# A change to a kernel

A Trainium2 kernel in raw Bass. Each change is traced through the code before it is run; then its result is given, and at the end why.

## The inputs

From the reference program:

~~~python
D_MODEL = 1024
BATCH = 1
SEQ = 256
DEPTH = 2
N_MIXERS = 2
N_META = 16
Q_BLOCK = 128
SB_HEADS = 16
SB_HEAD_DIM = D_MODEL // SB_HEADS
DIFF_HEAD_DIM = 64
DIFF_HEADS = D_MODEL // (2 * DIFF_HEAD_DIM)
ROPE_THETA = 10000.0
D_FF = 2816
N_EXPERTS = 8
TOP_K = 2
D_FF_EXPERT = 3584
NORM_EPS = 1e-6
N_SB = (DEPTH + 1) // 2
N_DIFF = DEPTH // 2
N_DENSE = (DEPTH + 1) // 2
N_MOE = DEPTH // 2
kernel_name = "hybrid_stickbreaking_diffattn_moe"
_drawn_inputs = setup_inputs
def setup_inputs(seed: int = 0) -> dict:
    key = jax.random.key(seed)
    ks = jax.random.split(key, 20)
    f32 = jnp.float32
    def w(k, shape, fan_in):
        return jax.random.normal(k, shape, f32) * (fan_in ** -0.5)
    return {
        "x": jax.random.normal(ks[0], (BATCH, SEQ, D_MODEL), f32),
        "meta_tokens": jax.random.normal(ks[1], (N_META, D_MODEL), f32),
        "norm_gains": 1.0 + 0.05 * jax.random.normal(ks[2], (DEPTH, 2, D_MODEL), f32),
        "sb_w_qkv": w(ks[3], (N_SB, D_MODEL, 3 * D_MODEL), D_MODEL),
        "sb_w_o": w(ks[4], (N_SB, D_MODEL, D_MODEL), D_MODEL),
        "diff_w_qkv": w(ks[5], (N_DIFF, D_MODEL, 3 * D_MODEL), D_MODEL),
        "diff_w_o": w(ks[6], (N_DIFF, D_MODEL, D_MODEL), D_MODEL),
        "diff_subln": 1.0 + 0.05 * jax.random.normal(ks[7], (N_DIFF, 2 * DIFF_HEAD_DIM), f32),
        "diff_lambda_q1": 0.1 * jax.random.normal(ks[8], (N_DIFF, DIFF_HEAD_DIM), f32),
        "diff_lambda_k1": 0.1 * jax.random.normal(ks[9], (N_DIFF, DIFF_HEAD_DIM), f32),
        "diff_lambda_q2": 0.1 * jax.random.normal(ks[10], (N_DIFF, DIFF_HEAD_DIM), f32),
        "diff_lambda_k2": 0.1 * jax.random.normal(ks[11], (N_DIFF, DIFF_HEAD_DIM), f32),
        "ffn_w_gate": w(ks[12], (N_DENSE, D_MODEL, D_FF), D_MODEL),
        "ffn_w_up": w(ks[13], (N_DENSE, D_MODEL, D_FF), D_MODEL),
        "ffn_w_down": w(ks[14], (N_DENSE, D_FF, D_MODEL), D_FF),
        "moe_router": w(ks[15], (N_MOE, D_MODEL, N_EXPERTS), D_MODEL),
        "moe_w_gate": w(ks[16], (N_MOE, N_EXPERTS, D_MODEL, D_FF_EXPERT), D_MODEL),
        "moe_w_up": w(ks[17], (N_MOE, N_EXPERTS, D_MODEL, D_FF_EXPERT), D_MODEL),
        "moe_w_down": w(ks[18], (N_MOE, N_EXPERTS, D_FF_EXPERT, D_MODEL), D_FF_EXPERT),
        "final_norm": 1.0 + 0.05 * jax.random.normal(ks[19], (D_MODEL,), f32),
    }
def setup_inputs(seed=0):
    import zlib
    import numpy as np
    out = dict(_drawn_inputs(seed))
    spreads = {}
    factors = {'diff_lambda_k1': 8.0, 'diff_lambda_q2': 8.0}
    for name, (base, spread) in spreads.items():
        noise = np.random.default_rng([zlib.crc32(name.encode()), seed]).standard_normal(out[name].shape)
        drawn = base * np.exp(spread * noise) if base else spread * noise
        out[name] = __import__('jax').numpy.asarray(drawn.astype(out[name].dtype))
    for name, factor in factors.items():
        out[name] = (out[name] * factor).astype(out[name].dtype)
    return out
~~~

## The kernel

This version passes the check below. Parts that the changes do not touch are left out, as marked.

~~~python
import math
from contextlib import ExitStack
import numpy as np
import concourse.bass as bass
from concourse import mybir
F32 = mybir.dt.float32
F32R = mybir.dt.float32r
I32 = mybir.dt.int32
ALU = mybir.AluOpType
ACT = mybir.ActivationFunctionType
AX_X = mybir.AxisListType.X
P = 128
D = 1024
KD = D // P
META = 16
SEQ = 256
L = META + SEQ
HD = 64
SB_HEADS = D // HD
DIFF_HEADS = D // (2 * HD)
FF = 2816
NF = FF // P
E = 8
FE = 3584
EPS = 1e-6
LAMBDA_INIT = 0.8 - 0.6 * math.exp(-0.3)
SCALE = HD ** -0.5
MASKED = -1e30
CHUNK = 4096
WIDE = CHUNK // KD
HALF = WIDE // P * P
QT = SEQ // P
BANK = 512
# ... lines 34 to 36 left out
KEY_TILES = (KT0, KT1, KT2)
SCW = KT1[1] + KT1[2]
DIAG = KT2[2] + P
PAIRS = SB_HEADS // 2
SCORES = (2, 4)
PV_BANK, VT_BANK = 6, 7
C_SB_QKV = 0
C_SB_O = PAIRS
C_UP = C_SB_O + 2
N_UP = -(-FF // WIDE)
C_DOWN = C_UP + 2 * N_UP
N_DOWN = -(-NF // 4)
C_D_QKV = C_DOWN + N_DOWN
C_D_O = C_D_QKV + 6
C_MOE = C_D_O + 2
FC = FE // WIDE
CPU = 3 * FC
PIECES = CPU + 1
MAX_UNITS = E + 3
SUMS = (4, 7, 5, 6)
O_BANKS = (0, 1, 2, 3, VT_BANK, SCORES[1], SCORES[1] + 1, PV_BANK)
BACKS = (4, 5, 6, 7, 1, 2, 3, 4)
LOG_EXP = "natural_log_exp_and_others"
SILU = "silu_and_others"
TOKENS0 = (0, P, 2 * P)
TOKENS1 = (0, META, META + P)
def tile_rows(firsts, t):
    return (firsts + (L,))[t + 1] - firsts[t]
def up_tiles(i):
    return min(4, NF - 4 * i)
def constants():
    r = np.arange(P)
    ident = np.eye(P, dtype=np.float32)
    from_here = (r[:, None] >= r[None, :]).astype(np.float32)
    ones = np.ones((P, P), np.float32)
    before = (r[:, None] < r[None, :]).astype(np.float32)
# ... lines 73 to 82 left out
    desc = np.broadcast_to(np.arange(E, 0, -1, dtype=np.float32), (P, E))
    return {
        "c_base": np.concatenate([ident, ones], 1),
        "c_stick": np.concatenate([-from_here, -ones, ident, strict[:, 0:KT2[2]], strict], 1).astype(np.float32),
        "c_diff": np.concatenate([causal_bias, swap, cos, sin], 1).astype(np.float32),
        "c_route": np.concatenate([before, slots, desc, E - desc], 1).astype(np.float32),
    }
def build(nc, x, meta, gains, sb_qkv, sb_o, d_qkv, d_o, subln, lq1, lk1, lq2, lk2,
          ffn_gate, ffn_up, ffn_down, router, moe_gate, moe_up, moe_down, final_norm,
          c_base, c_stick, c_diff, c_route, out):
    ctx = ExitStack()
    with ctx:
        def sb(name, shape, dt=F32, where=ctx):
            return where.enter_context(nc.sbuf_tensor(name, shape, dt))
        def sem(name):
            return ctx.enter_context(nc.semaphore(name))
        ps = ctx.enter_context(nc.psum_tensor("ps", [P, 8, BANK], F32))
# ... lines 100 to 102 left out
        hT = sb("hT", [P, KD, L])
        xn = sb("xn", [P, KD * L])
        base = sb("base", [P, 2 * P])
        ident, ones = (base[:, i * P:(i + 1) * P] for i in range(2))
# ... lines 107 to 111 left out
        small = sb("small", [P, 20])
        neg_lam = sb("neg_lam", [P, 1])
        gsub = sb("gsub", [P, 1])
        rcon = sb("rcon", [P, 2 * P + 2 * E])
        wr = sb("wr", [P, KD, E])
        xn3 = xn[:].rearrange("p (k t) -> p k t", t=L)
        nd = DIFF_HEADS * SEQ
        def phase(make):
            with ExitStack() as own:
                return make(own)
        def parts(own):
            return (sb("xh", [P, KD * L + P - META], F32R, where=own),
                    sb("xl", [P, KD * L + P - META], F32R, where=own))
        def heads1(own):
            return {"probs": sb("probs", [P, 2, 4, L], where=own), "wT": sb("wT", [P, 2, 3 * P + SEQ], where=own),
                    "sq": sb("head_sq", [P, 2, SEQ], where=own), "o": sb("head_o", [P, 2, SEQ], where=own)}
        def layer0(own):
            b = {"vec_rows": sb("vec_rows", [48, P], where=own), "q": sb("q0", [P, 2, L], where=own),
                 "stick": sb("stick", [P, 3 * P + DIAG], F32R, where=own),
# ... lines 131 to 140 left out
            return b
        def feed_forward(own):
            return {"ah": sb("ah", [P, NF, L], F32R, where=own), "al": sb("al", [P, NF, L], F32R, where=own)}
        def layer1(own):
            return {"q": sb("q1", [P, nd], where=own), "k": sb("k1", [P, KD * L], where=own),
                    "v": sb("v1", [P, 3, D], where=own),
                    "oh": sb("oh1", [P, nd], F32R, where=own), "ol": sb("ol1", [P, nd], F32R, where=own),
                    "con": sb("con", [P, L + P + 2 * L], where=own), "stat": sb("stat", [P, 2, 16], where=own)}
        def experts(own):
            b = {}
            for name, shape in (("tok", [P, QT, D]), ("acc", [P, QT, D]), ("pick", [P, QT, P]), ("pay", [P, QT, P]),
                                ("payT", [P, SEQ]), ("sil", [P, BANK]), ("act", [P, BANK]), ("y", [P, D]),
                                ("r", [P, 10, QT, E]),
                                ("one", [P, 8, QT]), ("pos", [P, QT, 12]), ("gate", [P, QT, 12]),
                                ("over", [P, 20, E]), ("unit_f", [P, 16])):
                b[name] = sb(name, shape, where=own)
            for name, width in (("gh", KD * P), ("gl", KD * P), ("eah", BANK), ("eal", BANK)):
                b[name] = sb(name, [P, width], F32R, where=own)
            b["unit_i"] = sb("unit_i", [1, 16], I32, where=own)
            return b
        xh, xl = phase(parts)
        h1 = phase(heads1)
        sq3 = phase(lambda own: sb("sq3", [P, 4 * BANK], where=own))
        sb("overlay", [P, 2 * (KD * L + P - META)])
        b0, bf, b1, bm = phase(layer0), phase(feed_forward), phase(layer1), phase(experts)
        tokens_in, vec_rows = b0["tokens"], b0["vec_rows"]
# ... lines 167 to 171 left out
        wh_used, w_used = sem("wh_used"), sem("w_used")
# ... lines 173 to 196 left out
        logit_done, back_done, back_ev = sem("logit_done"), sem("back_done"), sem("back_ev")
        gap_ready, gap_exp, sel_ready, pos_done, routed = sem("gap_ready"), sem("gap_exp"), sem("sel_ready"), sem("pos_done"), sem("routed")
        tok_squared, tok_summed, rsT_scaled, acc_ev = sem("tok_squared"), sem("tok_summed"), sem("rsT_scaled"), sem("acc_ev")
        pick_ready, gathered, gh_ready, gl_ready = sem("pick_ready"), sem("gathered"), sem("gh_ready"), sem("gl_ready")
        esil_ready, eprod_ready = sem("esil_ready"), sem("eprod_ready")
        eT_done, eah_ready, eal_ready = sem("eT_done"), sem("eah_ready"), sem("eal_ready")
        pay_ready, payT_done, payT_ev = sem("pay_ready"), sem("payT_done"), sem("payT_ev")
        y_ev, sc_done, acc_done = sem("y_ev"), sem("sc_done"), sem("acc_done")
        fin_sq, fin_root, fin_ready = sem("fin_sq"), sem("fin_root"), sem("fin_ready")
        def cols(w, i):
            return w[:, WIDE * i:min(WIDE * (i + 1), w.shape[1])].rearrange("(k p) n -> p k n", p=P)
        def rows(w, i):
            return w[WIDE * i:min(WIDE * (i + 1), w.shape[0]), :].rearrange("(k p) n -> p k n", p=P)
        by_pair = sb_qkv[0].rearrange("(k p) (s g n) -> g s p k n", p=P, s=3, n=P)
        sources = [by_pair[i] for i in range(PAIRS)] + [cols(sb_o[0], i) for i in range(2)]
        for i in range(N_UP):
# ... lines 213 to 224 left out
        def piece(p):
            if p < CPU - 1:
                return (C_MOE + p) % 3, 0, CHUNK
            return (C_MOE + CPU - 1) % 3, (p - CPU + 1) * (CHUNK // 2), CHUNK // 2
        def landed(c):
            own = c // 3 + 1
            return 16 * (own + 2 * min(own, (PAIRS + 2 - c % 3) // 3))
        def raw_f(w):
            return w.bitcast(F32)
        def await_tile(eng, done, before, c, m, tiles):
            if m == tiles - 1:
                eng.wait_ge(w_used, c + 1)
            else:
                eng.wait_ge(done, before + m + 1)
        def tile_signal(ins, done, m, tiles):
            ins.then_inc(w_used if m == tiles - 1 else done, 1)
        block = ctx.enter_context(nc.Block())
        @block.sync
        def _(sp):
            sp.dma_start(base[:], c_base).then_inc(base_in, 16)
            sp.dma_start(tokens_in[0:META, 0, :], meta).then_inc(x_in, 16)
            sp.dma_start(tokens_in[META:P, 0, :], x[0, 0:P - META]).then_inc(x_in, 16)
            sp.dma_start(tokens_in[:, 1, :], x[0, P - META:2 * P - META]).then_inc(x_in, 16)
            sp.dma_start(tokens_in[0:META, 2, :], x[0, 2 * P - META:SEQ]).then_inc(x_in, 16)
            sp.wait_ge(vec_in, 96)
            for c, src in enumerate(sources):
                if c >= 3:
                    sp.wait_ge(wl_ready, c - 2)
                dst = raw[:, c % 3, 0:size[c]]
                if c < C_SB_O:
                    dst = dst.rearrange("p (k s n) -> p k s n", s=3, n=P)
                    for part_ in range(3):
                        sp.dma_start(dst[:, :, part_], src[part_]).then_inc(raw_landed[c % 3], 16)
                else:
                    dst = dst.rearrange("p (k n) -> p k n", n=src.shape[2])
                    sp.dma_start(dst, src).then_inc(raw_landed[c % 3], 16)
            def load_unit(u, e, first=False):
                for j, (kind, i) in enumerate(unit_chunks):
                    slot = (C_MOE + j) % 3
                    sp.wait_ge(wl_ready, u * PIECES + C_MOE + j - (2 if first or j >= 2 else 3))
                    w = weights_of[kind]
                    if kind == "d":
                        src = w[bass.ds(e * FE + WIDE * i, WIDE), :]
                    else:
                        src = w[bass.ds(e * D, D), WIDE * i:WIDE * (i + 1)]
                    src = src.rearrange("(k p) n -> p k n", p=P)
                    dst = raw[:, slot, :].rearrange("p (k n) -> p k n", n=src.shape[2])
                    sp.dma_start(dst, src).then_inc(raw_landed[slot], 16)
            load_unit(0, 0, first=True)
            with sp.Fori(1, E) as u:
                load_unit(u, u)
            sp.wait_ge(routed, 1)
            units = sp.value_load(bm["unit_i"][0:1, 15:16], min_val=E, max_val=MAX_UNITS)
            with sp.If(units > E):
                with sp.Fori(E, units) as u:
                    e = sp.value_load(bm["unit_i"][0:1, bass.ds(u, 1)], min_val=0, max_val=E - 1)
                    load_unit(u, e)
            for t in range(QT):
                sp.wait_ge(fin_ready, t + 1)
                sp.dma_start(out[0, t * P:(t + 1) * P], bm["tok"][:, t, :]).then_inc(stores, 16)
            sp.wait_ge(stores, 16 * QT)
        @block.gpsimd
        def _(pool):
            pool.dma_start(soft_row[:, 0:3 * P + DIAG], c_stick).then_inc(stick_in, 16)
            pool.dma_start(rcon[:], c_route).then_inc(route_in, 16)
            pool.dma_start(wr[:], router[0].rearrange("(k p) e -> p k e", p=P)).then_inc(route_in, 16)
            pool.wait_ge(w_used, C_D_QKV)
            pool.dma_start(b1["con"][:], c_diff).then_inc(diff_in, 16)
            pool.wait_ge(logit_done, 1)
            pool.wait_ge(back_done, 8)
            pool.dma_start(xn[:, 0:D], final_norm[None, :].to_broadcast([P, D])).then_inc(gain_in, 16)
        @block.scalar
        def _(act):
            def split_high(c):
                act.wait_ge(raw_landed[c % 3], landed(c))
                if c >= 2:
                    act.wait_ge(wh_used, c - 1)
                    act.wait_ge(wl_ready, c - 1)
                n = size[c]
                act.copy(wh[:, c % 2, 0:n], raw[:, c % 3, 0:n]).then_inc(wh_ready, 1)
            def a_step(ins):
                act_steps[0] += 1
                ins.then_inc(act_step, 1)
                act.wait_ge(act_step, act_steps[0])
            act_steps = [0]
            def gained_high(n, k):
                act.activation(xh[:, k * L:(k + 1) * L], hT[:, k, :], ACT.Identity,
                               scale=vecs[:, n * KD + k:n * KD + k + 1]).then_inc(xh_ready, 1)
            def square(n, k):
                act.activation(xn3[:, k, :], hT[:, k, :], ACT.Square).then_inc(squared, 1)
            def root(n):
                act.wait_ge(summed, n + 1)
                a_step(act.activation(var[:], ps[:, 7, 0:L], ACT.Identity, bias=eps[:, 0:1], scale=1.0 / D))
                a_step(act.activation(rs[:], var[:], ACT.Ln))
                act.activation(rs[:], rs[:], ACT.Exp, scale=-0.5).then_inc(rooted, 1)
# ... lines 320 to 370 left out
            def pair_keep_high(p):
                act.wait_ge(soft_ready, p + 1)
                if p:
                    act.wait_ge(soft_done, p)
                act.copy(b0["keep_h"][:], b0["soft"][:]).then_inc(kh_ready, 1)
            def pair_out_high(p):
                act.wait_ge(pv_done, p + 1)
                act.copy(b0["oh"][:, p * L:(p + 1) * L], ps[:, PV_BANK, 0:L]).then_inc(oh_ready, 1)
# ... lines 379 to 388 left out
            def residual_tile(n, k):
                act.wait_ge(residual, KD * (n - 1) + k + 1)
                gained_high(n, k)
# ... lines 392 to 466 left out
            act.activation(small[:, 16:18], small[:, 16:18], ACT.Exp, scale=-0.5).then_inc(rooted, 1)
            def unit_split(u, p):
                j = min(p, CPU - 1)
                slot, s, to = piece(p)
                act.wait_ge(raw_landed[slot], u * (16 * FC) + landed(C_MOE + j))
                act.wait_ge(wh_used, u * PIECES + C_MOE + p - 1)
                act.wait_ge(wl_ready, u * PIECES + C_MOE + p - 1)
                act.copy(wh[:, p % 2, 0:to], raw[:, slot, s:s + to]).then_inc(wh_ready, 1)
            unit_split(0, 0)
            act.wait_ge(rsT_scaled, 1)
            for n in range(4, 8):
                act.wait_ge(back_done, n + 1)
                act.mul(bm["tok"][:, n % 2, (n - 4) // 2 * BANK:((n - 4) // 2 + 1) * BANK], ps[:, BACKS[n], :],
                        rsT[:, n % 2:n % 2 + 1]).then_inc(back_ev, 1)
            unit_split(0, 1)
            def gathered_high(k):
                for h in range(2):
                    act.wait_ge(gathered, k * 2 + h - 1)
                    s = slice(h * BANK, (h + 1) * BANK)
                    act.copy(bm["gh"][:, s], ps[:, 5 + h, :]).then_inc(gh_ready, 1)
            gathered_high(1)
            act.wait_ge(gap_ready, 1)
            act.activation(bm["one"][:, 5, :], bm["one"][:, 4, :], ACT.Exp).then_inc(gap_exp, 1)
            act.preload_act_table_set(SILU)
            act.wait_ge(routed, 1)
            units = act.value_load(bm["unit_i"][0:1, 15:16], min_val=E, max_val=MAX_UNITS)
            def output_out(u):
                act.wait_ge(w_used, u * PIECES + C_MOE)
                for h in range(2):
                    act.copy(bm["y"][:, h * BANK:(h + 1) * BANK], ps[:, 2 + h, :]).then_inc(y_ev, 1)
            with act.Fori(0, units) as u:
                def turned_high(i):
                    act.wait_ge(eT_done, u * FC + i + 1)
                    act.copy(bm["eah"][:], ps[:, 4, :]).then_inc(eah_ready, 1)
                with act.If(u > 0):
                    unit_split(u, 0)
                    output_out(u)
                    unit_split(u, 1)
                for j, (kind, i) in enumerate(unit_chunks):
                    if j + 2 < CPU:
                        unit_split(u, j + 2)
                    if (kind, i) == ("g", 1):
                        turned_high(0)
                    if kind == "g":
                        act.wait_ge(w_used, u * PIECES + C_MOE + j + 1)
                        if i:
                            act.wait_ge(eprod_ready, u * FC + i)
                        act.activation(bm["sil"][:], ps[:, 0, :], ACT.Silu).then_inc(esil_ready, 1)
                    if kind == "d" and i + 1 < FC:
                        turned_high(i + 1)
                        if i + 1 == FC - 1:
                            unit_split(u, PIECES - 1)
                        if i + 1 == 3:
                            act.wait_ge(payT_done, u + 1)
                            act.copy(bm["payT"][:], ps[:, 7, 0:SEQ]).then_inc(payT_ev, 1)
                        if i + 1 == FC - 1:
                            gathered_high(u + 2)
            output_out(units)
            for t in range(QT):
                act.wait_ge(acc_done, units * 4 + 3 + t)
                act.activation(bm["tok"][:, t, :], bm["acc"][:, t, :], ACT.Square,
                               accum_out=small[:, 4 + t:5 + t]).then_inc(fin_sq, 1)
            act.wait_ge(fin_sq, QT)
            act.activation(small[:, 6:8], small[:, 4:6], ACT.Sqrt, bias=eps[:, 0:1], scale=1.0 / D).then_inc(fin_root, 1)
        @block.vector
        def _(dve):
            steps = [0]
            def step(ins):
                steps[0] += 1
                ins.then_inc(dve_step, 1)
                dve.wait_ge(dve_step, steps[0])
            def split_low(c):
                dve.wait_ge(wh_ready, c + 1)
                if c >= 2:
                    dve.wait_ge(w_used, c - 1)
                n = size[c]
                dve.tensor_tensor(wl[:, c % 2, 0:n], raw[:, c % 3, 0:n], raw_f(wh[:, c % 2, 0:n]),
                                  ALU.subtract).then_inc(wl_ready, 1)
            def gained_low(n, k):
                dve.wait_ge(xh_ready, KD * n + k + 1)
                s = slice(k * L, (k + 1) * L)
                dve.scalar_tensor_tensor(out=xl[:, s], in0=hT[:, k, :], scalar=vecs[:, n * KD + k:n * KD + k + 1],
                                         in1=raw_f(xh[:, s]), op0=ALU.mult, op1=ALU.subtract).then_inc(xl_ready, 1)
            def sum_squares(n):
                dve.wait_ge(squared, KD * (n + 1))
                dve.tensor_reduce(var[:], xn3.rearrange("p k t -> p t k"), AX_X, ALU.add).then_inc(square_sum, 1)
            def polish(n):
                dve.wait_ge(rooted, n + 1)
# ... lines 555 to 559 left out
            def feed_low(f):
                dve.wait_ge(ah_ready, f + 1)
                dve.tensor_tensor(bf["al"][:, f, :], xn3[:, f % 8, :], raw_f(bf["ah"][:, f, :]),
                                  ALU.subtract).then_inc(al_ready, 1)
            def add_tile(n, bank, first):
                dve.tensor_tensor(hT[:, n, first:L], hT[:, n, first:L], ps[:, bank, 0:L - first], ALU.add).then_inc(residual, 1)
# ... lines 566 to 609 left out
            def pair_keep_low(p):
                dve.wait_ge(kh_ready, p + 1)
                dve.tensor_tensor(b0["keep_l"][:], b0["soft"][:], raw_f(b0["keep_h"][:]), ALU.subtract).then_inc(kl_ready, 1)
# ... lines 613 to 617 left out
            def pair_out_low(p):
                dve.wait_ge(oh_ready, p + 1)
                s = slice(p * L, (p + 1) * L)
                dve.tensor_tensor(b0["ol"][:, s], ps[:, PV_BANK, 0:L], raw_f(b0["oh"][:, s]), ALU.subtract).then_inc(ol_ready, 1)
# ... lines 622 to 769 left out
            def unit_split(u, p):
                slot, s, to = piece(p)
                dve.wait_ge(wh_ready, u * PIECES + C_MOE + p + 1)
                dve.wait_ge(w_used, u * PIECES + C_MOE + p - 1)
                dve.tensor_tensor(wl[:, p % 2, 0:to], raw[:, slot, s:s + to], raw_f(wh[:, p % 2, 0:to]),
                                  ALU.subtract).then_inc(wl_ready, 1)
# ... lines 776 to 782 left out
                dve.tensor_copy(bm["acc"][:, n % 2, n // 2 * BANK:(n // 2 + 1) * BANK], ps[:, BACKS[n], :]).then_inc(acc_ev, 1)
# ... lines 784 to 809 left out
            step(dve.scalar_tensor_tensor(out=bm["pos"][:, :, 0:E],
                                          in0=ps[:, 7, 0:QT * E].rearrange("p (t e) -> p t e", e=E), scalar=1.0,
                                          in1=sel, op0=ALU.add, op1=ALU.mult))
            posp = bm["pos"][:, :, 0:E]
            def pick(u):
                for t in range(QT):
                    ins = dve.tensor_scalar(bm["pick"][:, t, :], slots, bm["pos"][:, t, bass.ds(u, 1)], None, ALU.is_equal)
                ins.then_inc(pick_ready, 1)
# ... lines 818 to 836 left out
            step(dve.tensor_scalar(unit_f[:, 15:16], unit_f[:, 15:16], float(E), None, ALU.add))
            dve.tensor_copy(bm["unit_i"][:], unit_f[0:1, :]).then_inc(routed, 1)
            def gathered_low(k):
                for h in range(2):
                    s = slice(h * BANK, (h + 1) * BANK)
                    dve.wait_ge(gh_ready, k * 2 + h - 1)
                    dve.tensor_tensor(bm["gl"][:, s], ps[:, 5 + h, :], raw_f(bm["gh"][:, s]), ALU.subtract).then_inc(gl_ready, 1)
            step(dve.tensor_tensor(gap, m2, m1, ALU.subtract))
            dve.wait_ge(rsT_scaled, 1)
            dve.tensor_tensor(gap, gap, rsT[:, 0:QT], ALU.mult).then_inc(gap_ready, 1)
            gathered_low(1)
            unit_split(0, 1)
# ... lines 849 to 858 left out
            step(ins)
            for j in range(MAX_UNITS - E):
                for t in range(QT):
                    ins = dve.tensor_tensor_reduce(over[:, 7 + 5 * j + 2 * t], over[:, 2 + j], bm["gate"][:, t, 0:E],
                                                   1.0, 0.0, ALU.mult, ALU.add, bm["gate"][:, t, E + j:E + j + 1])
            step(ins)
            dve.wait_ge(routed, 1)
            units = dve.value_load(bm["unit_i"][0:1, 15:16], min_val=E, max_val=MAX_UNITS)
            dve.wait_ge(acc_ev, 4)
            dve.nop().then_inc(acc_done, 4)
            def add_unit(u, first, end):
                for n in range(first, end):
                    dve.wait_ge(sc_done, u * 4 + n + 1)
                    a = bm["acc"][:, n % 2, n // 2 * BANK:(n // 2 + 1) * BANK]
                    dve.tensor_tensor(a, a, ps[:, SUMS[n], :], ALU.add).then_inc(acc_done, 1)
            with dve.Fori(0, units) as u:
                def turned_low(i):
                    dve.wait_ge(eah_ready, u * FC + i + 1)
                    dve.tensor_tensor(bm["eal"][:], ps[:, 4, :], raw_f(bm["eah"][:]), ALU.subtract).then_inc(eal_ready, 1)
                with dve.If(u > 0):
                    unit_split(u, 0)
                    add_unit(u, 0, 1)
                    unit_split(u, 1)
                for j, (kind, i) in enumerate(unit_chunks):
                    if kind == "u":
                        dve.wait_ge(esil_ready, u * FC + i + 1)
                        dve.wait_ge(w_used, u * PIECES + C_MOE + j + 1)
                        if i:
                            dve.wait_ge(eT_done, u * FC + i)
                        dve.tensor_tensor(bm["act"][:], bm["sil"][:], ps[:, 1, :], ALU.mult).then_inc(eprod_ready, 1)
                    if (kind, i) == ("g", 1):
                        turned_low(0)
                    if j + 2 < CPU:
                        unit_split(u, j + 2)
                    if (kind, i) == ("u", 0):
                        with dve.If(u > 0):
                            add_unit(u, 1, 4)
                    if kind == "d" and i + 1 < FC:
                        turned_low(i + 1)
                        if i + 1 == FC - 1:
                            unit_split(u, PIECES - 1)
                        if i == 1:
                            for t in range(QT):
                                ins = dve.tensor_scalar(bm["pay"][:, t, :], slots, bm["pos"][:, t, bass.ds(u, 1)],
                                                        bm["gate"][:, t, bass.ds(u, 1)], ALU.is_equal, ALU.mult)
                            ins.then_inc(pay_ready, 1)
                        if i == 2:
                            dve.wait_ge(gathered, u * 2 + 2)
                            pick(u + 1)
                        if i + 1 == FC - 1:
                            gathered_low(u + 2)
            add_unit(units, 0, 4)
            dve.wait_ge(gain_in, 16)
            dve.wait_ge(fin_root, 1)
            dve.reciprocal(small[:, 8:10], small[:, 6:8]).then_inc(fin_rec, 1)
            dve.wait_ge(fin_rec, 1)
            for t in range(QT):
                dve.scalar_tensor_tensor(out=bm["tok"][:, t, :], in0=bm["acc"][:, t, :], scalar=small[:, 8 + t:9 + t],
                                         in1=xn[:, 0:D], op0=ALU.mult, op1=ALU.mult).then_inc(fin_ready, 1)
        @block.tensor
        def _(pe):
            def chunk_products(c, tiles, k_tiles, ncols, outp, highs, lows, tile_free, last_done,
                               await_k=None, after_high=None, first=True, last=True):
                high, low = wh[:, c % 2, :], wl[:, c % 2, :]
                pe.wait_ge(wh_ready, c + 1)
                for m in range(tiles):
                    tile_free(m)
                    for k in range(k_tiles):
                        if await_k and m == 0:
                            await_k(k)
                        w = high[:, k * ncols + m * P:k * ncols + (m + 1) * P]
# ... lines 930 to 936 left out
                for m in range(tiles):
# ... lines 938 to 943 left out
                    elif m == tiles - 1:
                        ins.then_inc(w_used, 1)
            def norm_sum(n):
                pe.wait_ge(square_sum, n + 1)
                pe.matmul(ps[:, 7, 0:L], ones, var[:], start=True, stop=True).then_inc(summed, 1)
            def gained_parts(n):
                return lambda k: pe.wait_ge(xl_ready, KD * n + k + 1)
# ... lines 951 to 961 left out
            def part(x_, s, stride):
                return lambda k: x_[:, k * stride + s.start:k * stride + s.stop]
# ... lines 964 to 1115 left out
                    def tile_free(m):
                        if c > c0:
                            pe.wait_ge(residual, freed + m + 1)
                    def split_k(k):
                        pe.wait_ge(ol_ready, ready + k + 1)
# ... lines 1121 to 1134 left out
                    def after_high(m):
                        if c == C_UP and m == 3:
                            norm_sum(1)
# ... lines 1138 to 1142 left out
                def split_k(k):
                    pe.wait_ge(al_ready, 4 * i + k + 1)
                def tile_free(m):
                    if i == 0 and m == 4:
                        pe.wait_ge(prod_ready, NF)
# ... lines 1148 to 1262 left out
            ins.then_inc(logit_done, 1)
            pe.wait_ge(acc_ev, 4)
            for n in range(4, 8):
                turn_back(n)
# ... lines 1267 to 1273 left out
            pe.matmul(ps[:, 7, 2 * E:3 * E], ones, sel[:, 1], start=False, stop=True).then_inc(pos_done, 1)
            def gather(k, half):
                pe.wait_ge(pick_ready, k + 1)
                for f in range(4 * half, 4 * half + 4):
                    for t in range(QT):
                        ins = pe.matmul(ps[:, 5 + f // 4, f % 4 * P:(f % 4 + 1) * P], bm["tok"][:, t, f * P:(f + 1) * P],
                                        bm["pick"][:, t, :], start=(t == 0), stop=(t == QT - 1))
                ins.then_inc(gathered, 1)
            pe.wait_ge(back_ev, 4)
            gather(0, 0)
            gather(0, 1)
            pe.nop().then_inc(sc_done, 4)
            pe.wait_ge(routed, 1)
            units = pe.value_load(bm["unit_i"][0:1, 15:16], min_val=E, max_val=MAX_UNITS)
            with pe.Fori(0, units) as u:
                gh, gl = bm["gh"], bm["gl"]
                def up(i, kind):
                    j, bank = at[kind, i], 0 if kind == "g" else 1
                    high, low = wh[:, j % 2, :], wl[:, j % 2, :]
                    if i:
                        pe.wait_ge(esil_ready if kind == "g" else eprod_ready, u * FC + i)
                    pe.wait_ge(wh_ready, u * PIECES + C_MOE + j + 1)
                    for k in range(KD):
                        w, s = high[:, k * WIDE:(k + 1) * WIDE], slice(k * P, (k + 1) * P)
                        pe.matmul(ps[:, bank, :], gh[:, s], w, start=(k == 0), stop=False)
                        ins = pe.matmul(ps[:, bank, :], gl[:, s], w, start=False, stop=False)
                    ins.then_inc(wh_used, 1)
                    pe.wait_ge(wl_ready, u * PIECES + C_MOE + j + 1)
                    for k in range(KD):
                        s = slice(k * P, (k + 1) * P)
                        ins = pe.matmul(ps[:, bank, :], gh[:, s], low[:, k * WIDE:(k + 1) * WIDE], start=False, stop=(k == KD - 1))
                    ins.then_inc(w_used, 1)
                def down(i, k0=0, n=4):
                    p = at["d", i] + k0 // 2
                    high, low = wh[:, p % 2, :], wl[:, p % 2, :]
                    ah, al = bm["eah"], bm["eal"]
                    pe.wait_ge(eal_ready, u * FC + i + 1)
                    pe.wait_ge(wh_ready, u * PIECES + C_MOE + p + 1)
                    for k in range(n):
                        s = slice((k0 + k) * P, (k0 + k + 1) * P)
                        for h in range(2):
                            w = high[:, k * D + h * BANK:k * D + (h + 1) * BANK]
                            pe.matmul(ps[:, 2 + h, :], ah[:, s], w, start=(i == 0 and k == 0), stop=False)
                            ins = pe.matmul(ps[:, 2 + h, :], al[:, s], w, start=False, stop=False)
                    ins.then_inc(wh_used, 1)
                    pe.wait_ge(wl_ready, u * PIECES + C_MOE + p + 1)
                    for k in range(n):
                        s = slice((k0 + k) * P, (k0 + k + 1) * P)
                        for h in range(2):
                            w = low[:, k * D + h * BANK:k * D + (h + 1) * BANK]
                            ins = pe.matmul(ps[:, 2 + h, :], ah[:, s], w, start=False,
                                            stop=(i == FC - 1 and k0 + k == 3))
                    ins.then_inc(w_used, 1)
                pe.wait_ge(gl_ready, u * 2 + 2)
                def turn(i):
                    pe.wait_ge(eprod_ready, u * FC + i + 1)
                    if i:
                        pe.wait_ge(eal_ready, u * FC + i)
                    else:
                        pe.wait_ge(acc_done, u * 4 + 1)
                    for k in range(4):
                        s = slice(k * P, (k + 1) * P)
                        ins = pe.transpose(ps[:, 4, s], bm["act"][:, s], ident)
                    ins.then_inc(eT_done, 1)
                for i in range(FC):
                    up(i, "g")
                    if i == 1:
                        turn(0)
                    up(i, "u")
                    if i >= 1:
                        down(i - 1)
                        turn(i)
                    if i == 3:
                        pe.wait_ge(pay_ready, u + 1)
                        pe.wait_ge(acc_done, u * 4 + 4)
                        for t in range(QT):
                            ins = pe.transpose(ps[:, 7, t * P:(t + 1) * P], bm["pay"][:, t, :], ident)
                        ins.then_inc(payT_done, 1)
                    if i == 4:
                        gather(u + 1, 0)
                gather(u + 1, 1)
                down(FC - 1, 0, 2)
                down(FC - 1, 2, 2)
                pe.wait_ge(payT_ev, u + 1)
                pe.wait_ge(gl_ready, u * 2 + 4)
                for n in range(4):
                    half, t = n // 2, n % 2
                    if t == 0:
                        pe.wait_ge(y_ev, u * 2 + half + 1)
                    pe.matmul(ps[:, SUMS[n], :], bm["payT"][:, t * P:(t + 1) * P],
                              bm["y"][:, half * BANK:(half + 1) * BANK], start=True, stop=True).then_inc(sc_done, 1)
_INS = ["x", "meta_tokens", "norm_gains", "sb_w_qkv", "sb_w_o", "diff_w_qkv", "diff_w_o", "diff_subln",
        "diff_lambda_q1", "diff_lambda_k1", "diff_lambda_q2", "diff_lambda_k2", "ffn_w_gate", "ffn_w_up",
        "ffn_w_down", "moe_router", "moe_w_gate", "moe_w_up", "moe_w_down", "final_norm"]
def kernel(**inputs):
    import concourse.bacc as bacc
    from concourse.bass_utils import run_bass_kernel_spmd
    nc = bacc.Bacc("TRN2", target_bir_lowering=False, num_devices=1)
    arrays, args = {}, []
    for name, a in [(n, inputs[n]) for n in _INS] + list(constants().items()):
        a = np.ascontiguousarray(a)
        arrays[f"in_{name}"] = a
        args.append(nc.dram_tensor(f"in_{name}", a.shape, mybir.dt.from_np(a.dtype), kind="ExternalInput").ap())
    args.append(nc.dram_tensor("out", (1, SEQ, D), F32, kind="ExternalOutput").ap())
# ... lines 1378 to 1381 left out
~~~

## The check

Each version is built for the chip and then run in the instruction-level simulator with its race detector on. The run must end, and the outputs must be finite and agree with the reference within bounds. A version can fail by a data race, a semaphore race, a deadlock, NaN or inf, wrong values, a read of memory that it has not written, or a refusal by the build. The simulator fills memory that was never written with NaN and refuses most reads of bytes that still belong to an earlier tile.

## Change 1, to the kernel above

~~~diff
--- before.py
+++ after.py
@@ -53,6 +53,7 @@
 CPU = 3 * FC
 PIECES = CPU + 1
 MAX_UNITS = E + 3
+STORED = E - 1
 SUMS = (4, 7, 5, 6)
 O_BANKS = (0, 1, 2, 3, VT_BANK, SCORES[1], SCORES[1] + 1, PV_BANK)
 BACKS = (4, 5, 6, 7, 1, 2, 3, 4)
@@ -86,10 +87,11 @@
         "c_stick": np.concatenate([-from_here, -ones, ident, strict[:, 0:KT2[2]], strict], 1).astype(np.float32),
         "c_diff": np.concatenate([causal_bias, swap, cos, sin], 1).astype(np.float32),
         "c_route": np.concatenate([before, slots, desc, E - desc], 1).astype(np.float32),
+        "c_zero": np.zeros((P, D), np.float32),
     }
 def build(nc, x, meta, gains, sb_qkv, sb_o, d_qkv, d_o, subln, lq1, lk1, lq2, lk2,
           ffn_gate, ffn_up, ffn_down, router, moe_gate, moe_up, moe_down, final_norm,
-          c_base, c_stick, c_diff, c_route, out):
+          c_base, c_stick, c_diff, c_route, c_zero, out):
     ctx = ExitStack()
     with ctx:
         def sb(name, shape, dt=F32, where=ctx):
@@ -115,6 +117,10 @@
         rcon = sb("rcon", [P, 2 * P + 2 * E])
         wr = sb("wr", [P, KD, E])
         xn3 = xn[:].rearrange("p (k t) -> p k t", t=L)
+        flat = hT[:].rearrange("p k t -> p (k t)")
+        slot_rows = xn[:, D:2 * D]
+        token_slots = nc.dram_tensor("token_slots", (MAX_UNITS * P, D), F32)[:]
+        output_slots = nc.dram_tensor("output_slots", ((STORED + 1) * P, D), F32)[:]
         nd = DIFF_HEADS * SEQ
         def phase(make):
             with ExitStack() as own:
@@ -152,11 +158,12 @@
                                 ("payT", [P, SEQ]), ("sil", [P, BANK]), ("act", [P, BANK]), ("y", [P, D]),
                                 ("r", [P, 10, QT, E]),
                                 ("one", [P, 8, QT]), ("pos", [P, QT, 12]), ("gate", [P, QT, 12]),
-                                ("over", [P, 20, E]), ("unit_f", [P, 16])):
+                                ("over", [P, 20, E]), ("unit_f", [P, 16]), ("place", [P, 10, E]), ("row_f", [P, 8])):
                 b[name] = sb(name, shape, where=own)
             for name, width in (("gh", KD * P), ("gl", KD * P), ("eah", BANK), ("eal", BANK)):
                 b[name] = sb(name, [P, width], F32R, where=own)
             b["unit_i"] = sb("unit_i", [1, 16], I32, where=own)
+            b["row_i"] = sb("row_i", [P, 8], I32, where=own)
             return b
         xh, xl = phase(parts)
         h1 = phase(heads1)
@@ -203,6 +210,10 @@
         pay_ready, payT_done, payT_ev = sem("pay_ready"), sem("payT_done"), sem("payT_ev")
         y_ev, sc_done, acc_done = sem("y_ev"), sem("sc_done"), sem("acc_done")
         fin_sq, fin_root, fin_ready = sem("fin_sq"), sem("fin_root"), sem("fin_ready")
+        pool_step, zero_rows = sem("pool_step"), sem("zero_rows")
+        spread_in, slots_in, slots_used = sem("spread_in"), sem("slots_in"), sem("slots_used")
+        gates_ready, y_stored, y_free = sem("gates_ready"), sem("y_stored"), sem("y_free")
+        fetched, pooled = sem("fetched"), sem("pooled")
         def cols(w, i):
             return w[:, WIDE * i:min(WIDE * (i + 1), w.shape[1])].rearrange("(k p) n -> p k n", p=P)
         def rows(w, i):
@@ -288,11 +299,70 @@
             pool.dma_start(soft_row[:, 0:3 * P + DIAG], c_stick).then_inc(stick_in, 16)
             pool.dma_start(rcon[:], c_route).then_inc(route_in, 16)
             pool.dma_start(wr[:], router[0].rearrange("(k p) e -> p k e", p=P)).then_inc(route_in, 16)
+            pool.wait_ge(w_used, 4)
+            for u in range(1, STORED + 1):
+                pool.dma_start(token_slots[u * P:(u + 1) * P, :], c_zero).then_inc(zero_rows, 16)
+            pool.dma_start(output_slots[STORED * P:(STORED + 1) * P, :], c_zero).then_inc(zero_rows, 16)
             pool.wait_ge(w_used, C_D_QKV)
             pool.dma_start(b1["con"][:], c_diff).then_inc(diff_in, 16)
             pool.wait_ge(logit_done, 1)
             pool.wait_ge(back_done, 8)
             pool.dma_start(xn[:, 0:D], final_norm[None, :].to_broadcast([P, D])).then_inc(gain_in, 16)
+            steps = [0]
+            def step(ins):
+                steps[0] += 1
+                ins.then_inc(pool_step, 1)
+                pool.wait_ge(pool_step, steps[0])
+            r, over, place = bm["r"], bm["over"], bm["place"]
+            row_f, row_i = bm["row_f"], bm["row_i"]
+            numbers = rcon[:, 2 * P + E:2 * P + 2 * E]
+            here, there = place[:, 0], place[:, 1]
+            pool.wait_ge(routed, 1)
+            pool.tensor_scalar(here, numbers, float(P), -1.0, ALU.mult, ALU.add)
+            step(pool.tensor_scalar(there, over[:, 1], float(P), float(P * (E - 2) - 1), ALU.mult, ALU.add))
+            step(pool.tensor_tensor(there, there, here, ALU.subtract))
+            for t in range(QT):
+                step(pool.tensor_scalar(place[:, 2 + t], bm["pos"][:, t, 0:E], P + 0.5, None, ALU.is_gt))
+                step(pool.tensor_tensor(place[:, 2 + t], place[:, 2 + t], there, ALU.mult))
+                step(pool.tensor_tensor(place[:, 2 + t], place[:, 2 + t], bm["pos"][:, t, 0:E], ALU.add))
+                step(pool.tensor_tensor(place[:, 2 + t], place[:, 2 + t], here, ALU.add))
+                for choice in range(2):
+                    step(pool.tensor_tensor(place[:, 4 + 2 * t + choice], place[:, 2 + t], r[:, 2 if choice == 0 else 5, t],
+                                            ALU.mult))
+            for half in (4, 2):
+                step(pool.tensor_tensor(place[:, 4:8, 0:half], place[:, 4:8, 0:half], place[:, 4:8, half:2 * half], ALU.add))
+            step(pool.tensor_tensor(row_f[:, 0:4], place[:, 4:8, 0], place[:, 4:8, 1], ALU.add))
+            step(pool.tensor_scalar(row_f[:, 4:8], row_f[:, 0:4], float(STORED * P), None, ALU.min))
+            step(pool.tensor_copy(row_i[:], row_f[:]))
+            def token_row(c):
+                return bass.IndirectOffsetOnAxis(ap=row_i[:, c:c + 1], axis=0)
+            pool.wait_ge(zero_rows, 16 * (STORED + 1))
+            pool.wait_ge(back_ev, 4)
+            for t in range(QT):
+                for choice in range(2):
+                    pool.indirect_dma_start(token_slots, token_row(2 * t + choice), bm["tok"][:, t, :], None).then_inc(spread_in, 16)
+            pool.wait_ge(spread_in, 64)
+            pool.nop().then_inc(y_free, 1)
+            for u in range(1, STORED + 1):
+                if u >= 2:
+                    pool.wait_ge(slots_used, u - 1)
+                pool.dma_start(slot_rows, token_slots[u * P:(u + 1) * P, :]).then_inc(slots_in, 16)
+                pool.wait_ge(y_ev, 2 * u + 2)
+                pool.dma_start(output_slots[(u - 1) * P:u * P, :], bm["y"][:]).then_inc(y_stored, 16)
+                pool.wait_ge(y_stored, 16 * u)
+                pool.nop().then_inc(y_free, 1 if u < STORED else 1 + MAX_UNITS)
+            pool.wait_ge(gates_ready, 1)
+            pool.wait_ge(acc_ev, 4)
+            for t in range(QT):
+                for choice in range(2):
+                    pool.indirect_dma_start(flat[:, choice * D:(choice + 1) * D], None, output_slots,
+                                            token_row(4 + 2 * t + choice)).then_inc(fetched, 16)
+                pool.wait_ge(fetched, 32 * (t + 1))
+                for choice in range(2):
+                    part_ = flat[:, choice * D:(choice + 1) * D]
+                    step(pool.tensor_scalar(part_, part_, bm["one"][:, 6 + choice, t:t + 1], None, ALU.mult))
+                    step(pool.tensor_tensor(bm["acc"][:, t, :], bm["acc"][:, t, :], part_, ALU.add))
+            pool.nop().then_inc(pooled, 1)
         @block.scalar
         def _(act):
             def split_high(c):
@@ -492,16 +562,15 @@
             units = act.value_load(bm["unit_i"][0:1, 15:16], min_val=E, max_val=MAX_UNITS)
             def output_out(u):
                 act.wait_ge(w_used, u * PIECES + C_MOE)
+                act.wait_ge(y_free, u)
                 for h in range(2):
                     act.copy(bm["y"][:, h * BANK:(h + 1) * BANK], ps[:, 2 + h, :]).then_inc(y_ev, 1)
-            with act.Fori(0, units) as u:
+            act.nop().then_inc(y_ev, 2)
+            act.nop().then_inc(payT_ev, STORED)
+            def unit_body(u, scatter):
                 def turned_high(i):
                     act.wait_ge(eT_done, u * FC + i + 1)
                     act.copy(bm["eah"][:], ps[:, 4, :]).then_inc(eah_ready, 1)
-                with act.If(u > 0):
-                    unit_split(u, 0)
-                    output_out(u)
-                    unit_split(u, 1)
                 for j, (kind, i) in enumerate(unit_chunks):
                     if j + 2 < CPU:
                         unit_split(u, j + 2)
@@ -516,11 +585,22 @@
                         turned_high(i + 1)
                         if i + 1 == FC - 1:
                             unit_split(u, PIECES - 1)
-                        if i + 1 == 3:
+                        if scatter and i + 1 == 3:
                             act.wait_ge(payT_done, u + 1)
                             act.copy(bm["payT"][:], ps[:, 7, 0:SEQ]).then_inc(payT_ev, 1)
                         if i + 1 == FC - 1:
                             gathered_high(u + 2)
+            with act.Fori(0, STORED) as u:
+                with act.If(u > 0):
+                    unit_split(u, 0)
+                    output_out(u)
+                    unit_split(u, 1)
+                unit_body(u, False)
+            with act.Fori(STORED, units) as u:
+                unit_split(u, 0)
+                output_out(u)
+                unit_split(u, 1)
+                unit_body(u, True)
             output_out(units)
             for t in range(QT):
                 act.wait_ge(acc_done, units * 4 + 3 + t)
@@ -862,23 +942,23 @@
                     ins = dve.tensor_tensor_reduce(over[:, 7 + 5 * j + 2 * t], over[:, 2 + j], bm["gate"][:, t, 0:E],
                                                    1.0, 0.0, ALU.mult, ALU.add, bm["gate"][:, t, E + j:E + j + 1])
             step(ins)
+            dve.nop().then_inc(gates_ready, 1)
+            dve.nop().then_inc(pick_ready, STORED)
+            dve.nop().then_inc(pay_ready, STORED)
             dve.wait_ge(routed, 1)
             units = dve.value_load(bm["unit_i"][0:1, 15:16], min_val=E, max_val=MAX_UNITS)
             dve.wait_ge(acc_ev, 4)
-            dve.nop().then_inc(acc_done, 4)
+            dve.nop().then_inc(acc_done, 4 * E)
             def add_unit(u, first, end):
+                dve.wait_ge(pooled, 1)
                 for n in range(first, end):
                     dve.wait_ge(sc_done, u * 4 + n + 1)
                     a = bm["acc"][:, n % 2, n // 2 * BANK:(n // 2 + 1) * BANK]
                     dve.tensor_tensor(a, a, ps[:, SUMS[n], :], ALU.add).then_inc(acc_done, 1)
-            with dve.Fori(0, units) as u:
+            def unit_body(u, scatter):
                 def turned_low(i):
                     dve.wait_ge(eah_ready, u * FC + i + 1)
                     dve.tensor_tensor(bm["eal"][:], ps[:, 4, :], raw_f(bm["eah"][:]), ALU.subtract).then_inc(eal_ready, 1)
-                with dve.If(u > 0):
-                    unit_split(u, 0)
-                    add_unit(u, 0, 1)
-                    unit_split(u, 1)
                 for j, (kind, i) in enumerate(unit_chunks):
                     if kind == "u":
                         dve.wait_ge(esil_ready, u * FC + i + 1)
@@ -890,23 +970,34 @@
                         turned_low(0)
                     if j + 2 < CPU:
                         unit_split(u, j + 2)
-                    if (kind, i) == ("u", 0):
-                        with dve.If(u > 0):
+                    if scatter and (kind, i) == ("u", 0):
+                        with dve.If(u > STORED):
                             add_unit(u, 1, 4)
                     if kind == "d" and i + 1 < FC:
                         turned_low(i + 1)
                         if i + 1 == FC - 1:
                             unit_split(u, PIECES - 1)
-                        if i == 1:
+                        if scatter and i == 1:
                             for t in range(QT):
                                 ins = dve.tensor_scalar(bm["pay"][:, t, :], slots, bm["pos"][:, t, bass.ds(u, 1)],
                                                         bm["gate"][:, t, bass.ds(u, 1)], ALU.is_equal, ALU.mult)
                             ins.then_inc(pay_ready, 1)
-                        if i == 2:
+                        if scatter and i == 2:
                             dve.wait_ge(gathered, u * 2 + 2)
                             pick(u + 1)
                         if i + 1 == FC - 1:
                             gathered_low(u + 2)
+            with dve.Fori(0, STORED) as u:
+                with dve.If(u > 0):
+                    unit_split(u, 0)
+                    unit_split(u, 1)
+                unit_body(u, False)
+            with dve.Fori(STORED, units) as u:
+                unit_split(u, 0)
+                with dve.If(u > STORED):
+                    add_unit(u, 0, 1)
+                unit_split(u, 1)
+                unit_body(u, True)
             add_unit(units, 0, 4)
             dve.wait_ge(gain_in, 16)
             dve.wait_ge(fin_root, 1)
@@ -1282,10 +1373,18 @@
             pe.wait_ge(back_ev, 4)
             gather(0, 0)
             gather(0, 1)
-            pe.nop().then_inc(sc_done, 4)
+            def turn_slots(u, half):
+                pe.wait_ge(slots_in, u * 16)
+                for f in range(4 * half, 4 * half + 4):
+                    ins = pe.transpose(ps[:, 5 + half, f % 4 * P:(f % 4 + 1) * P], slot_rows[:, f * P:(f + 1) * P], ident)
+                ins.then_inc(gathered, 1)
+                if half:
+                    pe.nop().then_inc(slots_used, 1)
+            pe.nop().then_inc(sc_done, 4 * E)
+            pe.nop().then_inc(payT_done, STORED)
             pe.wait_ge(routed, 1)
             units = pe.value_load(bm["unit_i"][0:1, 15:16], min_val=E, max_val=MAX_UNITS)
-            with pe.Fori(0, units) as u:
+            def unit_body(u, scatter):
                 gh, gl = bm["gh"], bm["gl"]
                 def up(i, kind):
                     j, bank = at[kind, i], 0 if kind == "g" else 1
@@ -1309,6 +1408,8 @@
                     ah, al = bm["eah"], bm["eal"]
                     pe.wait_ge(eal_ready, u * FC + i + 1)
                     pe.wait_ge(wh_ready, u * PIECES + C_MOE + p + 1)
+                    if i == 0:
+                        pe.wait_ge(y_ev, u * 2 + 2)
                     for k in range(n):
                         s = slice((k0 + k) * P, (k0 + k + 1) * P)
                         for h in range(2):
@@ -1329,7 +1430,7 @@
                     pe.wait_ge(eprod_ready, u * FC + i + 1)
                     if i:
                         pe.wait_ge(eal_ready, u * FC + i)
-                    else:
+                    elif scatter:
                         pe.wait_ge(acc_done, u * 4 + 1)
                     for k in range(4):
                         s = slice(k * P, (k + 1) * P)
@@ -1343,25 +1444,37 @@
                     if i >= 1:
                         down(i - 1)
                         turn(i)
-                    if i == 3:
+                    if scatter and i == 3:
                         pe.wait_ge(pay_ready, u + 1)
                         pe.wait_ge(acc_done, u * 4 + 4)
                         for t in range(QT):
                             ins = pe.transpose(ps[:, 7, t * P:(t + 1) * P], bm["pay"][:, t, :], ident)
                         ins.then_inc(payT_done, 1)
                     if i == 4:
-                        gather(u + 1, 0)
-                gather(u + 1, 1)
+                        if scatter:
+                            gather(u + 1, 0)
+                        else:
+                            turn_slots(u + 1, 0)
+                if scatter:
+                    gather(u + 1, 1)
+                else:
+                    turn_slots(u + 1, 1)
                 down(FC - 1, 0, 2)
                 down(FC - 1, 2, 2)
+                if not scatter:
+                    return
                 pe.wait_ge(payT_ev, u + 1)
                 pe.wait_ge(gl_ready, u * 2 + 4)
                 for n in range(4):
                     half, t = n // 2, n % 2
                     if t == 0:
-                        pe.wait_ge(y_ev, u * 2 + half + 1)
+                        pe.wait_ge(y_ev, u * 2 + half + 3)
                     pe.matmul(ps[:, SUMS[n], :], bm["payT"][:, t * P:(t + 1) * P],
                               bm["y"][:, half * BANK:(half + 1) * BANK], start=True, stop=True).then_inc(sc_done, 1)
+            with pe.Fori(0, STORED) as u:
+                unit_body(u, False)
+            with pe.Fori(STORED, units) as u:
+                unit_body(u, True)
 _INS = ["x", "meta_tokens", "norm_gains", "sb_w_qkv", "sb_w_o", "diff_w_qkv", "diff_w_o", "diff_subln",
         "diff_lambda_q1", "diff_lambda_k1", "diff_lambda_q2", "diff_lambda_k2", "ffn_w_gate", "ffn_w_up",
         "ffn_w_down", "moe_router", "moe_w_gate", "moe_w_up", "moe_w_down", "final_norm"]
~~~

### Trace

1. Hunks in order.
 - `STORED = 7`; a `c_zero` constant and matching argument.
 - `flat` aliases hT, `slot_rows = xn[:, D:2*D]`, and two DRAM tensors are added: 1408 and 1024 rows of 1024.
 - `place`, `row_f` and `row_i` join the expert buffers; twelve semaphores are added.
 - Pool: zero fills, row arithmetic, four scatters, seven slot loads and y stores, four gathers, and accumulation into acc.
 - ACT: `output_out` waits on `y_free`; nops pre-credit `y_ev` and `payT_ev`; the loop splits at 7.
 - DVE: nops credit `pick_ready`, `pay_ready` and `acc_done`; `add_unit` waits on `pooled`; units below 7 lose pay, pick and add.
 - PE: `turn_slots` fills banks 5 and 6 for units 1 to 7; nops credit `sc_done` and `payT_done`; `down` gains a `y_ev` wait.

2. Arguments and space. `constants()` yields c_zero last and `out` is appended after it, which matches the signature. The new SBUF is 320+32+32 bytes per partition. The expert set starts with tok and acc of 8 KiB each and stays below the `ah`/`al` pair at 2·22·272·4 = 47872 bytes, so the peak need not move. The buffers that shift (gh onwards) are first written after the back transposes, when layer 1 is over.

3. Row numbers. `numbers` is E−desc = 0..7, so `here` = 128e−1. `pos` is (count+1)·sel, one-based. Position 1 of expert 3 gives 1+383 = 384, which is row 3·128. For position 129, `here` cancels: 129 + 128·over + 767, which is 1024 when over is 1. The maximum position is 256, so an expert has at most one extra unit, and the largest row with over = 3 is 1407 < 1408. How `over[:, 1]` and `r` 2 and 5 are filled is left out. The result is masked by choice and halved 8→4→2→1 into columns 2t+choice, as the DMAs use them. The copy `row_f[:, 4:8]` clamps at 896, the zero row, so expert 7 and extras contribute nothing here; the payT path handles them.

4. Is an unwritten DRAM row read? Slot loads cover token rows 128..1023; `for u in range(1, STORED + 1)` zeroes exactly those, and `wait_ge(zero_rows, 128)` covers seven fills plus the output fill, eight in all. Gathers read output rows within 0..896: rows 0..895 come from seven stores and 896 from the fill. Unused slots hold zero rows and give finite y. Row uniqueness holds within each scatter, since each selected token has its own position; repeated source rows in the gathers are harmless.

5. Pool step ordering. `here` carries no increment, but the next instruction does and is waited on. The Trainium skill's PSUM page gives GpSimd as a strict FIFO queue, and each core serves its own partitions of both, so `here` is written before `there - here`. Every later dependent operation is in `step`. All operands are in SBUF, so the PSUM ban is not met.

6. `slots_used` comes from `pe.nop()`. The Trainium skill's PSUM page says a nop increment is not a completion signal, because it can fire with the transpose in flight. Can the load for u=2 then overwrite `slot_rows` under the transposes of slot 1? Pool first passes `wait_ge(y_ev, 4)` of trip 1. That needs `output_out(1)`, which waits for all of unit 0's `w_used`; its last matmuls follow both `turn_slots(1, ·)` on PE, and matmuls complete in program order. For u=7 the wait is y_ev 14, from output_out(6), after turn_slots(6). The nop is therefore not the only guard, and this access is ordered.

7. `y` and `y_free`. Initial 1 after the scatters; output_out(1) needs 1. Trips 1..6 bring it to 7, and output_out(7) needs 7, meaning unit 5's y is stored. Trip 7 waits for y_ev 16 = 2 + 14, stores unit 6's y at rows 768..895, and adds 12, reaching 19. output_out(8) needs 8, so it cannot overwrite early; 11 is the most asked. The store itself is awaited with `y_stored` 16u.

8. Banks 2 and 3. Removing the scatter removes PE's wait on `y_ev` for the early units. The new `wait_ge(y_ev, u*2 + 2)` before `down(0)` restores it: unit 0 sees the nop's 2; unit 1 needs 4, both copies of output_out(1). The scatter matmuls at u=7 need 17 and 18, from output_out(8), matching `half + 3`. No cycle arises: output_out(u) depends on unit u−1 and on Pool's earlier store.

9. Banks 4 to 7. For units below 7, turn(0) loses `acc_done`; bank 4's last readers are covered because `down(FC - 1)` waited `eal_ready` earlier on PE, and in unit 0 by `back_ev` 4. Banks 5 and 6 are guarded by `gl_ready` ≥ 2u+2 at unit start. `gathered` stands at 2 after gather(0), 4 after unit 0's turn_slots, and 16 after unit 6; pick(8) waits for 16 and gathered_high(9) for 17 and 18.

10. Counts at the split. `pick_ready` is 1+7 = 8 and gather(8) needs 9, given by pick(8). `pay_ready`, `payT_done` and `payT_ev` stand at 7 and unit 7 needs 8, from the real producer. `sc_done` is 32, then 36 after unit 7; add_unit(8) needs 33..36. `acc_done` is 32; unit 7 needs 29 and 32, unit 8 needs 33 and 36. With units = 8, the final add needs sc_done 36 and reaches acc_done 36; ACT needs 35 and 36. The zero-trip case of the second loop does not arise since units ≥ 8.

11. Does a nop credit stand in for an unfinished producer? DVE's nops follow `step(ins)`, whose wait on a later FIFO instruction implies pick(0) finished. The sc_done and payT_done nops on PE precede any real increment. These waits are not met early.

12. acc, tok and the aliases. Pool adds into acc after `acc_ev` 4; DVE's next touch waits on `pooled`, issued after the last step. Pool reaches it once output_out(7) has run, early in unit 7, so add_unit in unit 8 or at the end cannot block Pool. tok is scattered after `back_ev` 4 and rewritten only after `acc_done` of the final add, behind `pooled`. hT and xn are reused after `logit_done` and `back_done` 8, past the turn-back; slot_rows does not meet `xn[:, 0:D]`. `one` 6 and 7 follow `gates_ready`; the lines writing them are left out.

13. Concurrent scatters. Four indirect writes to token_slots are in flight together under one semaphore; only the full 64 is awaited, and their real rows are disjoint. A detector that took the whole tensor as the footprint would object; the Trainium skill does not say.

14. Weighing. No printed line gives a definite fault. The riskiest access is the reload of `slot_rows` behind a nop credit, closed by `pool.wait_ge(y_ev, 2 * u + 2)`. Remaining doubt lies in the unseen `over`, `r` and `one` lines and the scatters' footprint. The forecast is a pass.

Verdict before the run: it passes the check (chance of passing: 75 in 100).

### Result

The version passed the check. It also gave the right result on a Trainium2 chip.

## Why change 1 passed

A near version produced NaN or inf:

~~~text
NonfiniteError: token_slots has 84992 nan elements, 64.84375%
~~~

From that version to this one:

~~~diff
--- before.py
+++ after.py
@@ -88,8 +88,9 @@
         "c_diff": np.concatenate([causal_bias, swap, cos, sin], 1).astype(np.float32),
         "c_route": np.concatenate([before, slots, desc, E - desc], 1).astype(np.float32),
+        "c_zero": np.zeros((P, D), np.float32),
     }
 def build(nc, x, meta, gains, sb_qkv, sb_o, d_qkv, d_o, subln, lq1, lk1, lq2, lk2,
           ffn_gate, ffn_up, ffn_down, router, moe_gate, moe_up, moe_down, final_norm,
-          c_base, c_stick, c_diff, c_route, out):
+          c_base, c_stick, c_diff, c_route, c_zero, out):
     ctx = ExitStack()
     with ctx:
@@ -210,5 +211,5 @@
         y_ev, sc_done, acc_done = sem("y_ev"), sem("sc_done"), sem("acc_done")
         fin_sq, fin_root, fin_ready = sem("fin_sq"), sem("fin_root"), sem("fin_ready")
-        pool_step, zeroed, zero_rows = sem("pool_step"), sem("zeroed"), sem("zero_rows")
+        pool_step, zero_rows = sem("pool_step"), sem("zero_rows")
         spread_in, slots_in, slots_used = sem("spread_in"), sem("slots_in"), sem("slots_used")
         gates_ready, y_stored, y_free = sem("gates_ready"), sem("y_stored"), sem("y_free")
@@ -299,4 +300,8 @@
             pool.dma_start(rcon[:], c_route).then_inc(route_in, 16)
             pool.dma_start(wr[:], router[0].rearrange("(k p) e -> p k e", p=P)).then_inc(route_in, 16)
+            pool.wait_ge(w_used, 4)
+            for u in range(1, STORED + 1):
+                pool.dma_start(token_slots[u * P:(u + 1) * P, :], c_zero).then_inc(zero_rows, 16)
+            pool.dma_start(output_slots[STORED * P:(STORED + 1) * P, :], c_zero).then_inc(zero_rows, 16)
             pool.wait_ge(w_used, C_D_QKV)
             pool.dma_start(b1["con"][:], c_diff).then_inc(diff_in, 16)
@@ -309,8 +314,4 @@
                 ins.then_inc(pool_step, 1)
                 pool.wait_ge(pool_step, steps[0])
-            pool.memset(slot_rows, 0.0).then_inc(zeroed, 1)
-            pool.wait_ge(zeroed, 1)
-            pool.dma_start(token_slots[STORED * P:(STORED + 1) * P, :], slot_rows).then_inc(zero_rows, 16)
-            pool.dma_start(output_slots[STORED * P:(STORED + 1) * P, :], slot_rows).then_inc(zero_rows, 16)
             r, over, place = bm["r"], bm["over"], bm["place"]
             row_f, row_i = bm["row_f"], bm["row_i"]
@@ -336,5 +337,5 @@
             def token_row(c):
                 return bass.IndirectOffsetOnAxis(ap=row_i[:, c:c + 1], axis=0)
-            pool.wait_ge(zero_rows, 32)
+            pool.wait_ge(zero_rows, 16 * (STORED + 1))
             pool.wait_ge(back_ev, 4)
             for t in range(QT):
~~~

The easiest place to break is a row of `token_slots` that no token fills. Each load `pool.dma_start(slot_rows, token_slots[u * P:(u + 1) * P, :])` takes 128 whole rows, while the four scatters write only the rows given to real tokens. The passing version fills rows 128 to 1023 from `c_zero` in `for u in range(1, STORED + 1)` and holds the scatters behind `pool.wait_ge(zero_rows, 16 * (STORED + 1))`, so the zeros land first and cannot overwrite tokens.

The near version zeroed only `token_slots[STORED * P:(STORED + 1) * P, :]`, rows 896 to 1023. In slots 1 to 6 every row that no token took stayed unwritten. Its message fits one slot: 84992 is 64.84375% of 131072 = 128 × 1024, so 83 rows were NaN and 45 held tokens. Likely this is the load of slot 1, the first one loaded; the message does not name the slot.

The rule is the checker's: memory never written holds NaN. The message shows it applies to `token_slots` in DRAM. What leftover DRAM bytes would do to a chip's output is not run.

The trace in hindsight. The forecast was right. Step 4 decided it: it asked whether an unwritten DRAM row is read, and closed that with the seven token fills, the eighth fill of the output slot and the wait of 128. The near version lacks six of those seven token fills: it fills only slot 7 and the output slot.

Step 1 is false in "twelve semaphores are added": the hunk adds ten.

Step 14 ranked the `slot_rows` reload as riskiest. Its ordering through `y_ev` recounts correctly, but the near run failed elsewhere.

Steps 3 and 12 rested on left-out lines for `over`, `r` and `one`; the correct result settles those. Step 13's doubt about a whole-tensor footprint for the concurrent scatters is settled for this detector: no race was reported. The counts of steps 6 to 10 hold.

To carry over. When a change packs rows into a DRAM buffer by a data-dependent scatter and reads it back in whole slots, check that every row of every slot read is filled first and that the fill is awaited before the scatter.
